# A change to a kernel

A Trainium2 kernel in raw Bass. Each change is traced through the code before it is run; then its result is given, and at the end why.

## The inputs

From the reference program:

~~~python
D_MODEL = 1024
BATCH = 1
SEQ = 256
DEPTH = 1
MIX_WIDTH = D_MODEL
RWKV_WIDTH = MIX_WIDTH // 2
POOL_WIDTH = MIX_WIDTH - RWKV_WIDTH
HEAD_SIZE = 64
N_HEADS = RWKV_WIDTH // HEAD_SIZE
D_DECAY_LORA = max(32, int(round(1.8 * RWKV_WIDTH ** 0.5 / 32)) * 32)
D_AAA_LORA = max(32, int(round(1.8 * RWKV_WIDTH ** 0.5 / 32)) * 32)
D_GATE_LORA = max(32, int(round(0.6 * RWKV_WIDTH ** 0.8 / 32)) * 32)
POOL_WINDOWS = (2, 4, 8, 16)
N_POOL_GROUPS = len(POOL_WINDOWS)
POOL_GROUP = POOL_WIDTH // N_POOL_GROUPS
D_FF = 256 * ((8 * D_MODEL // 3 + 255) // 256)
SPLIT_SIZES = (RWKV_WIDTH, RWKV_WIDTH, RWKV_WIDTH, D_DECAY_LORA, D_AAA_LORA, D_GATE_LORA, POOL_WIDTH)
RWKV_COLS = sum(SPLIT_SIZES[:6])
IN_COLS = sum(SPLIT_SIZES)
RMS_EPS = 1e-6
GN_EPS = 64e-5
L2_EPS = 1e-12
MIX_WIDTH_2 = D_MODEL
HEAD_DIM = 64
SWA_Q_HEADS = 8
SWA_KV_HEADS = 2
SWA_GROUP = SWA_Q_HEADS // SWA_KV_HEADS
WINDOW = 128
BLOCK = 128
DIFF_HEADS = 4
DIFF_VDIM = 2 * HEAD_DIM
Q_BLOCK = 128
def setup_inputs(seed=0):
    out = dict(first_inputs(seed))
    for name, value in second_inputs(seed + 1).items():
        if name != "x":
            out[name + "_2"] = value
    return out
def setup_inputs(seed=0):
    import zlib
    import numpy as np
    out = dict(_drawn_inputs(seed))
    spreads = {}
    factors = {'w_lora_up': 5.965,
     'a0': 3.165,
     'ln_b': 2.758,
     'g_mix_2': 3.094,
     'sinks_2': 8.0,
     'g_diff_2': 5.406,
     'g_cross_2': 8.0,
     'g_mem_2': 8.0,
     'g_mlp_2': 9.703,
     'g_final_2': 7.953}
    for name, (base, spread) in spreads.items():
        noise = np.random.default_rng([zlib.crc32(name.encode()), seed]).standard_normal(out[name].shape)
        drawn = base * np.exp(spread * noise) if base else spread * noise
        out[name] = __import__('jax').numpy.asarray(drawn.astype(out[name].dtype))
    for name, factor in factors.items():
        out[name] = (out[name] * factor).astype(out[name].dtype)
    return out
~~~

## The kernel

This version passes the check below. Parts that the changes do not touch are left out, as marked.

~~~python
import math
from contextlib import ExitStack
import numpy as np
import concourse.bass as bass
from concourse import mybir
F32 = mybir.dt.float32
F32R = mybir.dt.float32r
I32 = mybir.dt.int32
ALU = mybir.AluOpType
ACT = mybir.ActivationFunctionType
AX_X = mybir.AxisListType.X
P = 128
D = 1024
T = 256
NT = T // P
KC = D // P
# ... lines 17 to 19 left out
FC = FF // P
# ... lines 21 to 36 left out
LEAD = 4
# ... lines 38 to 42 left out
B_CKV = B_FFN2 + 3 * FC
N_CKV = 2 * KC
B_WIN2 = B_CKV + N_CKV
N_WIN2 = 18
B_WOUT2 = B_WIN2 + N_WIN2
B_CQ = B_WOUT2 + KC
B_CO = B_CQ + KC
# ... lines 50 to 102 left out
def build(nc, t, out):
    ctx = ExitStack()
    with ctx:
# ... lines 106 to 121 left out
        PS = [ctx.enter_context(nc.psum_tensor(f"ps{i}", [P, 512], F32)) for i in range(8)]
# ... lines 123 to 226 left out
        CK = ar(19456, KC, T)
        CVT = ar(21504, NT, D)
        CLOW = ar(23552, 2, T)
        CTM = ar(24064, 2, T)
        RRB_MEM = ar(18432, T)
# ... lines 232 to 236 left out
        def sems(names):
            return [ctx.enter_context(nc.semaphore(n)) for n in names.split()]
        unit_used, quarter_used, hi_ready, lo_ready = \
            sems("unit_used quarter_used hi_ready lo_ready")
        const_in, table_in, rows_zero, rows_in, first_in, warm_set, mem_in, small_in, gain_in, pos_in = \
            sems("const_in table_in rows_zero rows_in first_in warm_set mem_in small_in gain_in pos_in")
        out_done, = sems("out_done")
        vec_tp, vec_ready, ss, rms, xn, tp, xt_hi = \
            sems("vec_tp vec_ready ss rms xn tp xt_hi")
        xt_ready, x_upd, rrb_mm, rrb_ready, fac_ready = \
            sems("xt_ready x_upd rrb_mm rrb_ready fac_ready")
        g_low, g_raw, g_sum, silu, u_low, u_sum, h_val, h_hi, h_ready = \
            sems("g_low g_raw g_sum silu u_low u_sum h_val h_hi h_ready")
        r_low, r_sum, r_hi, r_ready = \
            sems("r_low r_sum r_hi r_ready")
        w_zero, w_sum, w_lerp, w_mix, lora_act, lora_mm, sw_done, sa_done, cc_ready, k2_ready, pr_ready = \
            sems("w_zero w_sum w_lerp w_mix lora_act lora_mm sw_done sa_done cc_ready k2_ready pr_ready")
        sg_done, sq_ready, ssq_mm, ec_ready, dec_done, kk_ready, bp_ready = \
            sems("sg_done sq_ready ssq_mm ec_ready dec_done kk_ready bp_ready")
        bp_mm, bon_done, tok_mm, tok_ev, nrm_inv, nrm_mm, omk_ready, ec_base = \
            sems("bp_mm bon_done tok_mm tok_ev nrm_inv nrm_mm omk_ready ec_base")
        lk_mm, y_first, x1_mm, x1_ev, mm_mm, mm_ev, mm_ready, t_mm, t_ev, xy_mm, xy_ev, yf_ev, yf_zero = \
            sems("lk_mm y_first x1_mm x1_ev mm_mm mm_ev mm_ready t_mm t_ev xy_mm xy_ev yf_ev yf_zero")
        t6_mm, t6_ev, y12_mm, y12_ev, s_r_mm, s_r_ev, s_u_mm, s_u_ev, s_y_mm, s_y_ev, s_s_mm, s_s_ev = \
            sems("t6_mm t6_ev y12_mm y12_ev s_r_mm s_r_ev s_u_mm s_u_ev s_y_mm s_y_ev s_s_mm s_s_ev")
        mean_mm, gd_ready, var_mm, gn_inv, gn_mm, gn_std, bias_ready, gain_ready, y_val, y_hi, yt_ready = \
            sems("mean_mm gd_ready var_mm gn_inv gn_mm gn_std bias_ready gain_ready y_val y_hi yt_ready")
        pooled, pool_mm, pool_hi = \
            sems("pooled pool_mm pool_hi")
        rope_arg, rope_tab, lam_arg, lam_exp, q_low, q_sum, rope_mm, rope_done = \
            sems("rope_arg rope_tab lam_arg lam_exp q_low q_sum rope_mm rope_done")
        vt_mm, vt_ev, sc_mm, sc_sum, sc_max, sc_exp, p_ready, pt_mm = \
# ... lines 269 to 276 stand in the diff
        block = ctx.enter_context(nc.Block())
        def bc(ap, n):
            return ap.rearrange("p (a b) -> p a b", a=1).broadcast_to([P, n, ap.shape[-1]])
        class Count:
            def __init__(self):
                self.n = 0
            def next(self):
                self.n += 1
                return 1
        RMS_NORMS = (0, 1, 2, 4)
        NTP = {"ffn1": 0, "mix": 1, "ffn2": 2, "mem": 3, "mix2": 4, "cross": 5, "mlp": 6}
        UPD = {"mix": 1, "ffn2": 2, "mix2": 4, "cross": 5, "mlp": 6}
        RRB_N = {"ffn1": 1, "mix": 2, "ffn2": 3, "mem": 4, "mix2": 5}
        JOBS = [("swa", 1, [0, 2]), ("swa", 1, [4, 6]), ("swa", 1, [1, 3]), ("swa", 1, [5, 7]),
                ("swa", 0, [0, 2, 4, 6]), ("swa", 0, [1, 3, 5, 7]),
                ("diff", 1, [0, 2]), ("diff", 1, [1, 3]), ("diff", 1, [4, 6]), ("diff", 1, [5, 7]),
                ("diff", 0, [0, 2, 4, 6]), ("diff", 0, [1, 3, 5, 7])]
        BLOCKS = [[(j, m, kb) for m in range(2) for kb in range(2)] for j in range(4)] + \
                 [[(j, m, 0) for m in range(4)] for j in (4, 5)] + \
                 [[(j, m, kb) for m in range(2) for kb in range(2)] for j in (6, 8)] + \
                 [[(10, m, 0) for m in range(4)]]
        W_BANKS, Q_BANKS, C_BANKS = (4, 5, 2, 3), (4, 5, 0, 1), (4, 5, 6, 7)
# ... lines 299 to 306 left out
        def _(sp):
# ... lines 308 to 354 left out
            for i in range(N_CKV):
                load(B_CKV + i, 0, cols("w_ckv_2", i * P))
# ... lines 357 to 360 left out
            for i in range(KC):
                load(B_CQ + i, 0, cols("w_cq_2", i * P))
# ... lines 363 to 381 left out
        def _(pe):
            def mm(o, st, mv, start=True, stop=True):
                return pe.matmul(o, st, mv, start=start, stop=stop, skip_group_check=True)
            def a_unit(n, dn, bank, after=None):
                pe.wait_ge(lo_ready, n + 1 + dn)
                s = n % RING
                for c in range(KC):
                    if after and c % 2 == 0:
                        pe.wait_ge(xt_ready, 4 * NTP[after] + c // 2 + 1)
                    cs = slice(c * P, (c + 1) * P)
                    mm(bank[:, :], whi[:, s, cs], XT[:, c, :], start=(c == 0), stop=False)
                    last = mm(bank[:, 0:T], wlo[:, s, cs], XT[:, c, 0:T], start=False, stop=(c == KC - 1))
                last.then_inc(unit_used, 1)
            def a_unit_summed(n, bank, after=None):
                pe.wait_ge(lo_ready, n + 1)
                s = n % RING
                for c in range(KC):
                    if after and c % 2 == 0:
                        pe.wait_ge(xt_ready, 4 * NTP[after] + c // 2 + 1)
                    cs = slice(c * P, (c + 1) * P)
                    mm(bank[:, 0:T], whi[:, s, cs], XT[:, c, 0:T], start=(c == 0), stop=False)
                    mm(bank[:, 0:T], whi[:, s, cs], XT[:, c, T:2 * T], start=False, stop=False)
                    last = mm(bank[:, 0:T], wlo[:, s, cs], XT[:, c, 0:T], start=False, stop=(c == KC - 1))
                last.then_inc(unit_used, 1)
# ... lines 406 to 410 left out
            def b_half(n, dn, act, tt, start=False, stop=False):
# ... lines 412 to 418 left out
                if tt == NT - 1:
                    last.then_inc(unit_used, 1)
# ... lines 421 to 438 left out
            def b_last(n, act):
                b_banks(n, act, 0, 2)
                b_banks(n, act, 1, 1).then_inc(unit_used, 1)
            def norm_t(name):
                src = MEMX if name == "mem" else X
                for h in range(2):
                    for tt in range(NT):
                        if name == "mem":
# ... lines 447 to 457 left out
            def ffn(b, f):
                J = FC * f
                def gate_up(j, n, dn=0, dj=0, after=None):
                    if J + j >= 2:
                        pe.wait_ge(h_ready, J + j - 1 + dj)
                    a_unit(b + n, dn, PS[4 + j % 2], after)
                    a_unit(b + n + 1, dn, PS[6 + j % 2])
# ... lines 465 to 482 left out
                if f:
                    pe.wait_ge(h_ready, 2 * FC)
                    norm_t("mem")
                pe.wait_ge(h_ready, J + FC)
                b_last(b + 65, H[:, 21 % 2, :])
            def mix():
# ... lines 489 to 500 left out
                for i in range(N_WIN):
                    if i >= 4:
                        pe.wait_ge(w_sum, i - 3)
                    a_unit_summed(B_WIN + i, PS[W_BANKS[i % 4]], None if i else "mix")
# ... lines 505 to 703 left out
                solved(1)
                variance(0)
                fill_in()
                outputs(1)
                deviations(0)
                fill_in()
                mean(1)
                fill_in()
                variance(1)
                fill_in()
                deviations(1)
                for c in range(4):
                    pe.wait_ge(yt_ready, 4 + 1)
                    if c < 3:
                        b_half(B_WOUT + 4 + c, 0, XT[:, c, :], 0)
                    else:
                        b_banks(B_WOUT + 4 + c, XT[:, c, :], 0, 2)
                for c in range(4):
                    pe.wait_ge(yt_ready, 4 + 2)
                    if c < 3:
                        b_half(B_WOUT + 4 + c, 0, XT[:, c, :], 1)
                    else:
# ... lines 726 to 733 stand in the diff
                        last = pe.transpose(PS[6 + i % 2][:, tt * P:(tt + 1) * P], CTM[:, i % 2, tt * P:(tt + 1) * P],
                                            ident)
                    last.then_inc(ct_mm, 1)
                for i in range(N_CKV):
# ... lines 738 to 745 stand in the diff
                        pe.wait_ge(rrb_ready, RRB_N["mem"])
                        row_scale(PS[6], RRB_N["mix2"])
                    if i - 1 == KC:
                        pe.wait_ge(rrb_ready, RRB_N["mix2"])
                    if i - 1 >= KC:
                        turn_value(i - 1)
                turn_value(N_CKV - 1)
                pe.wait_ge(ct_ev, KC)
                norm_t("mix2")
                n_rope = n_vt = 0
                for i in range(N_WIN2 + 1):
                    if i < N_WIN2:
                        if i >= 4:
                            pe.wait_ge(q_sum, i - 3)
                        a_unit(B_WIN2 + i, 0, PS[Q_BANKS[i % 4]], None if i else "mix2")
                    k = i - 1
                    if k < 0:
                        continue
                    pe.wait_ge(q_sum, k + 1)
                    if k == 5 or k >= 14:
                        if n_vt >= 2:
                            pe.wait_ge(vt_ev, n_vt - 1)
# ... lines 768 to 839 left out
                    o = PS[c // 2][hp, (c % 2) * T:(c % 2 + 1) * T]
                    j, m = 2 * (h % 2) + h // 4, (h // 2) % 2
                    mm(o[:, 0:P], VT2[:, 0, kv], pt(4 + h % 2, h // 2, 0))
                    mm(o[:, P:T], VT2[:, 0, kv], pt(j, m, 0), stop=False)
                    last = mm(o[:, P:T], VT2[:, 1, kv], pt(j, m, 1), start=False)
                    if h % 4 == 3:
                        last.then_inc(pv_mm, 1)
                for n in range(NT):
                    pe.wait_ge(od_norm, n + 1)
                for b in range(2):
                    for h in (2 * b, 2 * b + 1):
                        for n in range(NT):
                            last = pe.transpose(PS[4 + b][:, (h % 2) * T + n * P:(h % 2) * T + (n + 1) * P],
                                                ODN[:, n, h * P:(h + 1) * P], ident)
                    last.then_inc(odt_mm, 1)
                for c in range(KC):
                    pe.wait_ge(yt_ready, N_MIXED + max(4, c + 1))
                    if c < KC - 1:
                        b_unit(B_WOUT2 + c, 0, XT[:, c, :], start=(c == 0))
                    else:
                        b_last(B_WOUT2 + c, XT[:, c, :])
            def cross():
# ... lines 862 to 868 stand in the diff
                for j in range(4):
# ... lines 870 to 881 stand in the diff
                        for n in range(NT):
                            last = mm(PS[4 + h][:, kb * T + n * P:kb * T + (n + 1) * P],
                                      CSC[:, 2 * n + h // 2, (h % 2) * T + kb * P:(h % 2) * T + (kb + 1) * P],
                                      turner(6 + 2 * n + h // 2, h % 2))
                    last.then_inc(pt_mm, 1)
                for h in range(4):
                    pe.wait_ge(pt_ev, 9 + h + 1)
                    for d in range(2):
                        for kb in range(2):
                            last = mm(PS[4 + h][:, d * T:(d + 1) * T], CVT[:, kb, h * 2 * P + d * P:h * 2 * P + (d + 1) * P],
                                      CPT[:, h, kb * T:(kb + 1) * T], start=(kb == 0), stop=(kb == 1))
                    last.then_inc(pv_mm, 1)
                pe.wait_ge(sc_exp, 12 + 4)
                for c in range(KC):
                    pe.wait_ge(yt_ready, N_MIXED + KC + c + 1)
                    if c < KC - 1:
                        b_unit(B_CO + c, 0, XT[:, c, :], start=(c == 0))
                    else:
                        b_last(B_CO + c, XT[:, c, :])
            def mlp():
                def up(j, n, dn=0, dj=0, after=None):
                    if j >= 3:
                        pe.wait_ge(r_ready, j - 2 + dj)
                    a_unit(B_MLP + n, dn, PS[4 + j % 3], after)
# ... lines 906 to 942 left out
        def _(act):
            def split_hi(n, i=None):
                c = 16 * (n // RAW + 1)
                act.wait_ge(raw_full[n % RAW], c if i is None else i * (16 * RING // RAW) + c)
                if n >= RING:
                    act.wait_ge(unit_used, n - RING + 1 if i is None else i * RING + (n - RING + 1))
                act.activation(whi[:, n % RING, :], raw[:, n % RAW, :], ACT.Copy).then_inc(hi_ready, 1)
            splits = Count()
            def split_to(n):
                while splits.n < min(n, N_UNITS):
                    split_hi(splits.n)
                    splits.next()
# ... lines 955 to 968 left out
            def row_scale(dst, bank, q):
                act.wait_ge(rrb_mm, q)
                act.activation(dst, bank[:, 0:T], ACT.Copy).then_inc(rrb_ready, 1)
            def norm_hi(name, gain):
                q = NTP[name]
                for b in range(4):
                    act.wait_ge(tp, 4 * q + b + 1)
                    for c in (2 * b, 2 * b + 1):
                        ins = act.activation(XT[:, c, 0:T], PS[4 + b][:, (c % 2) * T:(c % 2 + 1) * T], ACT.Copy,
# ... lines 978 to 980 left out
            def ffn(b, f):
                J = FC * f
                def chunk(j, i=None):
# ... lines 984 to 993 left out
                    act.wait_ge(unit_used, b + n_gate + 1 + dn)
                    if J + j >= 2:
                        act.wait_ge(g_raw, J + j - 1 + dj)
                    act.activation(GL[:, q, :], PS[4 + q][:, T:2 * T], ACT.Copy).then_inc(g_low, 1)
                    next_split(1)
                    act.wait_ge(unit_used, b + n_up + 1 + dn)
                    if J + j >= 2:
                        act.wait_ge(u_sum, J + j - 1 + dj)
                    act.activation(UL[:, q, :], PS[6 + q][:, T:2 * T], ACT.Copy).then_inc(u_low, 1)
# ... lines 1003 to 1007 left out
                    if j >= 2:
                        act.wait_ge(unit_used, b + 3 * (j - 2) + 4 + 1 + dn)
                    act.activation(H[:, q, 0:T], HS[:, q, :], ACT.Copy).then_inc(h_hi, 1)
                    if j < FC - 1:
                        next_split(2)
                split_to(b + LEAD)
# ... lines 1014 to 1025 left out
                if f:
                    split_to(B_CKV + LEAD)
                    norm_hi("mem", "g_mem_2")
                    norm_sums(3, MEMX, 0)
            def low(i, n, bank, dst, sem_low, sem_sum, base=0):
                split_to(n + LEAD + 1)
                act.wait_ge(unit_used, n + 1)
                if base + i >= 2:
                    act.wait_ge(sem_sum, base + i - 1)
                act.activation(dst[:, i % 2, :], bank[:, T:2 * T], ACT.Copy).then_inc(sem_low, 1)
            def mix():
                def lerp(k):
# ... lines 1038 to 1041 left out
                    act.activation(WDF[:, k % 2, :], WRAW[:, k % 2, 0:T], ACT.Copy, scale=mu).then_inc(w_lerp, 1)
                def lora(f):
# ... lines 1044 to 1048 left out
                    act.activation(GG[:, f, :], gate[:, 0:T], ACT.Copy).then_inc(sg_done, 1)
                def key(f):
                    act.wait_ge(w_mix, 2 + f + 1)
                    act.activation(SQ[:, f, :], PK[:, f, :], ACT.Square, scale=vec("k_k", f)).then_inc(sq_ready, 1)
                    act.activation(KK[:, f, :], PK[:, f, :], ACT.Copy, scale=vec("k_k", f)).then_inc(ec_base, 1)
# ... lines 1054 to 1059 left out
                for i in range(N_WIN):
                    split_to(B_WIN + i + LEAD + 1)
                    if 1 <= i <= 14:
                        lerp(i - 1)
                    if i == 2:
# ... lines 1065 to 1067 left out
                        act.activation(LW[32:64, :], LBUF[32:64, 0, :], ACT.Copy).then_inc(lora_act, 1)
# ... lines 1069 to 1084 left out
                for b, dst in enumerate((VTOK[:, 0, :], VTOK[:, 1, :], BTOK, KTOK)):
                    act.wait_ge(tok_mm, b + 1)
                    act.activation(dst, PS[(2, 3, 6, 7)[b]][:, :], ACT.Copy).then_inc(tok_ev, 1)
                def four(cols):
                    return cols.rearrange("p (a b) -> p a b", a=4)
                for p in range(2):
                    for i in range(2):
# ... lines 1092 to 1094 left out
                        act.activation(XY[:, f, 0:T], PS[2 * f][:, 0:T], ACT.Copy).then_inc(x1_ev, 1)
                    for i in range(2):
# ... lines 1097 to 1099 left out
                        for hh in range(2):
                            act.activation(MM[:, f, hh, :, :], four(PS[2 * f + hh][:, :]), ACT.Copy).then_inc(mm_ev, 1)
                for k in range(1, 6):
                    for p in range(2):
                        for i, f in enumerate(PAIRS[p]):
                            act.wait_ge(xy_mm, 2 * (k - 1) + p + 1)
                            if k < 5:
                                act.activation(XY[:, f, :], PS[2 * f + 1][:, :], ACT.Copy).then_inc(xy_ev, 1)
                            else:
                                act.activation(YZ[f // 2][TOP, 4 * (f % 2):4 * (f % 2) + 4, TOP],
                                               four(PS[2 * f + 1][TOP, T:2 * T]), ACT.Copy)
                                act.activation(XY[TOP, f, 0:T], PS[2 * f + 1][TOP, 0:T], ACT.Copy).then_inc(xy_ev, 1)
                    if k == 1:
                        split_to(B_WOUT + RING)
                    if k == 3:
                        act.wait_ge(bias_ready, 1)
                        for f in range(NF):
                            ins = act.activation(GG[:, f, :], GG[:, f, :], ACT.Copy, scale=vec("ln_w", f))
                        ins.then_inc(gain_ready, 1)
                for g in range(2):
                    act.wait_ge(t6_mm, g + 1)
                    act.activation(TP[BOTTOM, 2 * g:2 * g + 2, :], PS[4 + 2 * g][BOTTOM, :].rearrange("p (a b) -> p a b",
                        a=2), ACT.Copy).then_inc(t6_ev, 1)
                for g in range(NF):
                    act.wait_ge(pool_mm, g // 2 + 1)
                    act.activation(XT[:, 4 + g, 0:T], PS[2 * (g // 2)][:, (g % 2) * T:(g % 2 + 1) * T], ACT.Copy,
                                   scale=vec("pool_scale", g)).then_inc(pool_hi, 1)
                for g in range(2):
                    act.wait_ge(y12_mm, g + 1)
                    act.activation(YZ[g][TOP, :, BOTTOM], PS[1 + 2 * g][TOP, :].rearrange("p (a b) -> p a b", a=8),
                                   ACT.Copy).then_inc(y12_ev, 1)
                def outward(c):
                    act.wait_ge(s_y_mm, c + 1)
                    act.activation(YO[:, :, c * P:(c + 1) * P], four(PS[7][:, :]), ACT.Copy).then_inc(s_y_ev, 1)
                def deviation(c):
                    act.wait_ge(var_mm, c + 1)
                    act.activation(GVR[0:8, c, :], PS[6 - 2 * c][0:8, 0:P], ACT.Sqrt, scale=1.0 / 64,
                                   bias=con("eps_group", 8)).then_inc(gn_std, 1)
                def upper(c):
                    act.wait_ge(y_val, c + 1)
                    act.activation(XT[:, 0:4, c * P:(c + 1) * P], YO[:, :, c * P:(c + 1) * P], ACT.Copy).then_inc(y_hi, 1)
                for c in range(NT):
                    act.wait_ge(s_r_mm, c + 1)
                    act.activation(RU[c][:, 0, :], PS[4][:, :], ACT.Copy).then_inc(s_r_ev, 1)
                    act.wait_ge(s_u_mm, c + 1)
                    act.activation(RU[c][:, 1, :], PS[5][:, :], ACT.Copy).then_inc(s_u_ev, 1)
                    if c:
                        split_to(B_WOUT + RING + 1)
                        deviation(0)
                    outward(c)
                upper(0)
                split_to(B_WOUT + RING + 2)
                deviation(1)
                upper(1)
                for c in range(2, LEAD + 1 + KC - RING - 1):
                    split_to(B_WOUT + RING + c + 1)
            def attention():
# ... lines 1157 to 1163 stand in the diff
                        row_scale(RRB_ATT, PS[6], RRB_N["mix2"])
                    if i - 2 >= KC:
                        value(i - 2)
                for i in (N_CKV - 2, N_CKV - 1):
                    value(i)
                norm_hi("mix2", "g_mix_2")
                n_vt = 0
                for i in range(N_WIN2 + 1):
                    if i < N_WIN2:
                        low(i, B_WIN2 + i, PS[Q_BANKS[i % 4]], CLOW, q_low, q_sum)
                    if i == 1:
                        act.wait_ge(lam_arg, 1)
                        act.activation(LEXP, LDOT, ACT.Exp).then_inc(lam_exp, 1)
                    k = i - 1
                    if k == 5 or k >= 14:
                        act.wait_ge(vt_mm, n_vt + 1)
                        for tt in range(NT):
                            ins = act.activation(VT2[:, tt, n_vt * P:(n_vt + 1) * P],
                                                 PS[7 - 4 * (n_vt % 2)][:, tt * P:(tt + 1) * P], ACT.Copy,
                                                 scale=RR[:, tt:tt + 1])
                        ins.then_inc(vt_ev, 1)
                        n_vt += 1
                split_to(B_WOUT2 + RING)
# ... lines 1187 to 1201 left out
                def turned(k):
                    act.wait_ge(pt_mm, k + 1)
                    act.activation(PTS[:, GROUPS[k], :], PS[4 + k % 4][:, :], ACT.Copy).then_inc(pt_ev, 1)
# ... lines 1205 to 1222 left out
                act.activation(ODS, ODS, ACT.Sqrt, scale=1.0 / P, bias=con("eps_block")).then_inc(od_std, 1)
                for c in range(4):
                    act.wait_ge(pv_mm, 2 + c // 2 + 1)
                    ins = act.activation(XT[:, c, 0:T], PS[c // 2][:, (c % 2) * T:(c % 2 + 1) * T], ACT.Copy)
                    if c % 2:
                        ins.then_inc(o_hi, 1)
                for h in range(4):
                    act.wait_ge(odt_mm, h // 2 + 1)
                    ins = act.activation(XT[:, 4 + h, 0:T], PS[4 + h // 2][:, (h % 2) * T:(h % 2 + 1) * T], ACT.Copy,
                        scale=GD8)
                    if h % 2:
                        ins.then_inc(o_hi, 1)
                for c in range(KC - 1):
                    split_to(B_WOUT2 + c + LEAD + 1)
            def value(i):
                k = i - KC
                act.wait_ge(ct_mm, k + 1)
                for tt in range(NT):
                    ins = act.activation(CVT[:, tt, k * P:(k + 1) * P], PS[6 + i % 2][:, tt * P:(tt + 1) * P], ACT.Copy,
                                         scale=RMEM[:, tt:tt + 1])
                ins.then_inc(ct_ev, 1)
            def cross():
# ... lines 1245 to 1251 stand in the diff
                for j in range(4):
                    act.wait_ge(sc_max, 12 + j + 1)
                    for m in range(2):
                        e, q = CSC[:, j, m * T:(m + 1) * T], 2 * j + m
                        ins = act.activation(e, PS[j][:, m * T:(m + 1) * T], ACT.Exp, scale=RQ16[:, j // 2:j // 2 + 1],
                                             bias=CNM[:, q:q + 1], accum_out=CSUM[:, q:q + 1])
                        if m:
                            ins.then_inc(sc_exp, 1)
                for h in range(4):
                    act.wait_ge(pt_mm, 9 + h + 1)
                    act.activation(CPT[:, h, :], PS[4 + h][:, :], ACT.Copy).then_inc(pt_ev, 1)
                for h in range(4):
                    act.wait_ge(pv_mm, 4 + h + 1)
                    for d in range(2):
                        ins = act.activation(XT[:, 2 * h + d, 0:T], PS[4 + h][:, d * T:(d + 1) * T], ACT.Copy)
                        if d:
                            ins.then_inc(o_hi, 1)
                for c in range(KC - 1):
                    split_to(B_CO + c + LEAD + 1)
            def mlp():
                def chunk(j, i=None):
                    dj, dn = (0, 0) if i is None else (i * 3, i * 6)
                    q = j % 3
                    def next_split(k):
                        n = B_MLP + 2 * j + LEAD + k
# ... lines 1277 to 1279 left out
                    act.wait_ge(unit_used, B_MLP + max(0, 2 * j - 1) + 1 + dn)
                    if j >= 3:
                        act.wait_ge(r_sum, j - 2 + dj)
                    act.activation(UL[:, q, :], PS[4 + q][:, T:2 * T], ACT.Copy).then_inc(r_low, 1)
                    act.wait_ge(h_val, 2 * FC + j + 1 + dj)
                    if j >= 3:
                        act.wait_ge(unit_used, B_MLP + 2 * (j - 3) + 2 + 1 + dn)
                    act.activation(H[:, q, 0:T], HS[:, q, :], ACT.Copy).then_inc(r_hi, 1)
                    next_split(1)
                split_to(B_MLP + LEAD)
# ... lines 1290 to 1302 left out
            split_to(1)
# ... lines 1304 to 1311 left out
            split_to(B_WIN + LEAD)
# ... lines 1313 to 1316 left out
            split_to(B_FFN2 + LEAD)
# ... lines 1318 to 1324 left out
        def _(dve):
            own = Count()
            add, sub, mul, mx, mn = ALU.add, ALU.subtract, ALU.mult, ALU.max, ALU.min
            def split_lo(n, i=None):
                dve.wait_ge(hi_ready, n + 1 if i is None else i * RING + (n + 1))
                if n >= RING:
                    dve.wait_ge(unit_used, n - RING + 1 if i is None else i * RING + (n - RING + 1))
# ... lines 1332 to 1334 left out
            def split_to(n):
                while splits.n < min(n, N_UNITS):
                    split_lo(splits.n)
                    splits.next()
# ... lines 1339 to 1375 left out
            def update_x(nth, end, scale=0):
                if scale:
                    dve.wait_ge(fac_ready, scale)
                for k in range(4):
                    if k < 3:
                        dve.wait_ge(quarter_used, 3 * (nth - 1) + k + 1)
                    else:
                        dve.wait_ge(unit_used, end)
                    tt = k // 2
                    xs = X[:, tt, (k % 2) * 512:(k % 2 + 1) * 512]
                    if scale:
                        dve.scalar_tensor_tensor(xs, PS[k][:, :], RFAC[:, tt:tt + 1], xs, mul, add).then_inc(x_upd, 1)
                    else:
                        dve.tensor_tensor(xs, PS[k][:, :], xs, add).then_inc(x_upd, 1)
            def angles(k, turn):
                C1, big = 6.28125, 12582912.0
                C2 = float(np.float32(2 * math.pi - C1))
                dve.tensor_scalar(RA[k], ANG, 1.0 / (2 * math.pi), turn, mul, add).then_inc(own_dve, own.next())
                dve.wait_ge(own_dve, own.n)
                dve.tensor_scalar(RA[k], RA[k], big, -big, add, add).then_inc(own_dve, own.next())
                dve.wait_ge(own_dve, own.n)
                dve.scalar_tensor_tensor(RA[2 + k], RA[k], -C1, ANG, mul, add).then_inc(own_dve, own.next())
                dve.wait_ge(own_dve, own.n)
                dve.scalar_tensor_tensor(RA[2 + k], RA[k], -C2, RA[2 + k], mul, add).then_inc(own_dve, own.next())
                dve.wait_ge(own_dve, own.n)
                dve.tensor_scalar(RA[k], RA[2 + k], turn * 2 * math.pi, 3.1415925, add, mn).then_inc(own_dve, own.next())
# ... lines 1402 to 1404 left out
            def position_part(part):
# ... lines 1406 to 1416 left out
                else:
                    for k in range(2):
# ... lines 1419 to 1422 left out
                        ins = dve.tensor_reduce(LDOT[:, k:k + 1], LAMV[:, 4, :], AX_X, add)
# ... lines 1424 to 1428 left out
            def ffn(b, f):
                J = FC * f
                def chunk(j, i=None):
# ... lines 1432 to 1443 left out
                    dve.tensor_tensor(GS[:, q, :], PS[4 + q][:, 0:T], GL[:, q, :], add).then_inc(g_raw, 1)
# ... lines 1445 to 1448 left out
                    dve.tensor_tensor(US[:, q, :], PS[6 + q][:, 0:T], UL[:, q, :], add).then_inc(u_sum, 1)
# ... lines 1450 to 1458 left out
                split_to(b + LEAD)
# ... lines 1460 to 1479 left out
                if f:
                    split_to(B_CKV + LEAD)
                    norm_lo("mem", "g_mem_2")
                update_x(2 * f + 1, b + 66, f + 1)
            def mix():
                CC8 = CC.rearrange("p f (c s) -> p (f c) s", c=2)
                ka, mu = VEC_ROWS["k_a"], VEC_ROWS["mu_shift"]
                dve.tensor_scalar(OMK, VEC[:, ka:ka + NF], -1.0, 1.0, mul, add).then_inc(omk_ready, 1)
                dve.tensor_scalar(OMM, VEC[:, mu:mu + 14], -1.0, 1.0, mul, add).then_inc(own_dve, own.next())
                def shift(k):
# ... lines 1490 to 1492 left out
                    dve.scalar_tensor_tensor(dst, WRAW[:, k % 2, 1:T + 1], rest_mu, WDF[:, k % 2, :], mul,
                                             add).then_inc(w_mix, 1)
                def decay(f):
                    dve.wait_ge(sw_done, f + 1)
                    for c in range(NT):
                        cs = slice(c * P, (c + 1) * P)
                        dve.tensor_tensor_scan(CC[:, f, cs], SW[:, f, cs], SW[:, f, cs], 0.0, add, mx).then_inc(own_dve, own.next())
# ... lines 1500 to 1521 left out
                for i in range(N_WIN):
                    split_to(B_WIN + i + LEAD + 1)
                    dve.wait_ge(unit_used, B_WIN + i + 1)
# ... lines 1525 to 1537 left out
                    if i == 10:
                        dve.wait_ge(cc_ready, NF)
                        dve.tensor_tensor(FAC, CC[:, :, P - 1], CM.rearrange("p (f c) -> p f c", c=2)[:, :, 1],
                                          add).then_inc(ec_ready, 1)
# ... lines 1542 to 1572 left out
                def window_sum(k):
# ... lines 1574 to 1580 left out
                    dve.tensor_tensor(dst, src[:, :, 2 * n - 1:], src[:, :, n - 1:PAD + T - n],
                                      add).then_inc(own_dve, own.next())
# ... lines 1583 to 1597 left out
                def strict(n):
# ... lines 1599 to 1605 left out
                    dve.tensor_tensor(ULK[:, f, :, 0:2, :], ULK[:, f, :, 0:2, :], one, add).then_inc(own_dve, own.next())
# ... lines 1607 to 1633 left out
                split_to(B_WOUT + RING)
                for k in range(2, 6):
# ... lines 1636 to 1646 left out
                    if k == 2:
                        dve.wait_ge(sg_done, NF)
                        for f in range(NF):
                            ins = dve.scalar_tensor_tensor(BON[:, f, :], BON[:, f, :], vec("ln_b", f), GG[:, f, :], add, mul)
# ... lines 1651 to 1659 left out
                def centre(c):
                    yo = YO[:, :, c * P:(c + 1) * P]
                    dve.wait_ge(mean_mm, c + 1)
                    dve.scalar_tensor_tensor(yo, four(PS[6 - 2 * c][:, :]), -1.0 / 64, yo, mul, add).then_inc(own_dve, own.next())
# ... lines 1664 to 1673 left out
                def finish(c):
# ... lines 1675 to 1679 left out
                    dve.tensor_tensor(yo, yo, BON[:, :, c * P:(c + 1) * P], add).then_inc(y_val, 1)
# ... lines 1681 to 1686 left out
                dve.wait_ge(dec_done, 4)
                dve.wait_ge(pool_mm, 2)
                for f in range(NF):
                    ins = dve.scalar_tensor_tensor(STB[:, f, :], PS[6][:, f * P:(f + 1) * P], FAC[:, f:f + 1], con("blk"),
                                                   mul, mul)
                ins.then_inc(s_s_ev, 1)
                centre(0)
                invert(0)
                split_to(B_WOUT + RING + 1)
                finish(0)
                centre(1)
                lower(0)
                split_to(B_WOUT + RING + 2)
                invert(1)
                finish(1)
                lower(1)
                for c in range(2, LEAD + 1 + KC - RING - 1):
                    split_to(B_WOUT + RING + c + 1)
                update_x(2, B_WOUT + KC)
            def attention():
                norm_scale(3, nth=RRB_N["mem"], rr=RMEM)
                dve.wait_ge(gain_in, 16)
# ... lines 1709 to 1725 stand in the diff
                dve.wait_ge(rrb_ready, RRB_N["mix2"])
                dve.wait_ge(lam_arg, 1)
                n_rope = 0
                for i in range(N_WIN2 + 1):
                    if i < N_WIN2:
                        split_to(B_WIN2 + i + LEAD + 1)
                        dve.wait_ge(q_low, i + 1)
                        dve.tensor_tensor(QKV[:, i, :], PS[Q_BANKS[i % 4]][:, 0:T], CLOW[:, i % 2, :],
                            add).then_inc(q_sum, 1)
                    k = i - 1
                    if k >= 0 and k != 5 and k < 14:
                        if n_rope == 0:
                            dve.wait_ge(rope_tab, 2)
                            dve.tensor_tensor(RC, RC, RRB_ATT, mul).then_inc(own_dve, own.next())
                            dve.tensor_tensor(RSN, RSN, RRB_ATT, mul).then_inc(own_dve, own.next())
                            dve.wait_ge(lam_exp, 1)
                            dve.tensor_tensor(NLAM, LEXP[:, 1:2], LEXP[:, 0:1], sub).then_inc(own_dve,
                                own.next())
                            dve.wait_ge(own_dve, own.n)
                            dve.tensor_scalar(NLAM, NLAM, -LAM_INIT, None, add).then_inc(own_dve, own.next())
                        dve.wait_ge(rope_mm, n_rope + 1)
                        dve.wait_ge(q_sum, k + 1)
# ... lines 1748 to 1752 left out
                        dve.tensor_tensor(QKV[:, k, :], RT[:, 0, :], RT[:, 1, :], add).then_inc(rope_done, 1)
# ... lines 1754 to 1756 left out
                split_to(B_WOUT2 + RING)
                dve.tensor_scalar(NSNK, SNK, -1.0, None, mul).then_inc(own_dve, own.next())
                def maxima(k):
# ... lines 1760 to 1766 left out
                    if n and kind == "swa":
                        a = CONST_COLS["prev"][0]
                        dve.scalar_tensor_tensor(s, ps, 0.125, bc(CON[:, a:a + 2 * P], m), mul,
                            add).then_inc(sc_sum, 1)
                    elif n:
                        dve.tensor_scalar(s[:, :, 0:P], ps[:, :, 0:P], 0.125, None, mul).then_inc(own_dve,
                            own.next())
                        dve.scalar_tensor_tensor(s[:, :, P:], ps[:, :, P:], 0.125, bc(con("diag"), m), mul,
                            add).then_inc(sc_sum, 1)
                    else:
                        dve.scalar_tensor_tensor(s, ps, 0.125, bc(con("diag"), m), mul, add).then_inc(sc_sum, 1)
                    dve.wait_ge(sc_sum, k + 1)
                    dve.wait_ge(own_dve, own.n)
                    if kind == "swa":
# ... lines 1781 to 1785 left out
                        dve.tensor_tensor(ESK[:, q], SNK[:, h], NMX[:, q], add).then_inc(sc_max, 1)
                    else:
                        dve.tensor_reduce(NMX[:, q], s, AX_X, mx, negate=True).then_inc(sc_max, 1)
                def invert_sums(k):
# ... lines 1790 to 1794 left out
                    if kind == "swa":
                        dve.tensor_tensor(SUM[:, q], SUM[:, q], ESK[:, q], add).then_inc(own_dve, own.next())
# ... lines 1797 to 1804 left out
                    maxima(k)
                    if k:
                        invert_sums(k - 1)
                invert_sums(11)
                dve.wait_ge(od_std, 1)
                dve.reciprocal(ODR, ODS).then_inc(own_dve, own.next())
                dve.wait_ge(own_dve, own.n)
                for n in range(NT):
                    dve.tensor_tensor(ODN[:, n, :].rearrange("p (a b) -> p a b", a=4),
                                      PS[2 + n][:, :].rearrange("p (a b) -> p a b", a=4),
                                      each(ODR[:, 4 * n:4 * n + 4]), mul).then_inc(od_norm, 1)
                for c in range(4):
                    dve.wait_ge(o_hi, c // 2 + 1)
                    rest(c, PS[c // 2][:, (c % 2) * T:(c % 2 + 1) * T]).then_inc(yt_ready, 1)
                for h in range(4):
                    dve.wait_ge(o_hi, 2 + h // 2 + 1)
                    rest(4 + h, PS[4 + h // 2][:, (h % 2) * T:(h % 2 + 1) * T], GD8).then_inc(yt_ready, 1)
                for c in range(KC - 1):
                    split_to(B_WOUT2 + c + LEAD + 1)
                update_x(4, B_WOUT2 + KC)
            def cross():
                norm_lo("cross", "g_cross_2")
# ... lines 1827 to 1833 stand in the diff
                        norm_scale(6)
                        dve.tensor_scalar(RQ16, RR, 1.0 / 16, None, mul).then_inc(own_dve, own.next())
                        dve.wait_ge(own_dve, own.n)
                split_to(B_CO + RING)
                def maxima(j):
                    dve.wait_ge(sc_mm, 12 + j + 1)
                    q = slice(2 * j, 2 * j + 2)
                    dve.tensor_reduce(CNM[:, q], PS[j][:, :].rearrange("p (m k) -> p m k", m=2), AX_X,
                                      mx).then_inc(own_dve, own.next())
                    dve.wait_ge(own_dve, own.n)
                    dve.tensor_scalar(CNM[:, q], CNM[:, q], RQ16[:, j // 2:j // 2 + 1], -1.0, mul, mul).then_inc(sc_max, 1)
                def normalise(j):
                    q = slice(2 * j, 2 * j + 2)
                    dve.wait_ge(sc_exp, 12 + j + 1)
                    dve.reciprocal(CREC[:, q], CSUM[:, q]).then_inc(own_dve, own.next())
                    dve.wait_ge(own_dve, own.n)
                    dve.tensor_tensor(turner(6 + j, 0, 2).rearrange("p (a b) -> p a b", a=2), bc(ident, 2),
                                      each(CREC[:, q]), mul).then_inc(cp_ready, 1)
                for j in range(4):
                    maxima(j)
                    if j:
                        normalise(j - 1)
# ... lines 1856 to 1860 left out
                for c in range(KC - 1):
                    split_to(B_CO + c + LEAD + 1)
                update_x(5, B_CO + KC)
            def mlp():
                def chunk(j, i=None):
                    dj = 0 if i is None else i * 3
                    q = j % 3
                    def next_split(k):
                        n = B_MLP + 2 * j + LEAD + k
# ... lines 1870 to 1873 left out
                    dve.tensor_tensor(US[:, q, :], PS[4 + q][:, 0:T], UL[:, q, :], add).then_inc(r_sum, 1)
# ... lines 1875 to 1881 left out
                split_to(B_MLP + LEAD)
# ... lines 1883 to 1894 left out
            split_to(1)
# ... lines 1896 to 1900 left out
            split_to(B_WIN + LEAD)
# ... lines 1902 to 1904 left out
            split_to(B_FFN2 + LEAD)
# ... lines 1906 to 1914 left out
        def _(pool):
# ... lines 1916 to 1932 left out
            for k in range(4):
                step = -(-(N_CONST - N_FIRST) // 4)
                a, e = N_FIRST + k * step, min(N_CONST, N_FIRST + (k + 1) * step)
                pool.wait_ge(unit_used, 8 + 6 * k)
# ... lines 1937 to 1981 left out
~~~

## The check

Each version is built for the chip and then run in the instruction-level simulator with its race detector on. The run must end, and the outputs must be finite and agree with the reference within bounds. A version can fail by a data race, a semaphore race, a deadlock, NaN or inf, wrong values, a read of memory that it has not written, or a refusal by the build. The simulator fills memory that was never written with NaN and refuses most reads of bytes that still belong to an earlier tile.

## Change 1, to the kernel above

~~~diff
--- before.py
+++ after.py
@@ -269,8 +269,8 @@
             sems("vt_mm vt_ev sc_mm sc_sum sc_max sc_exp p_ready pt_mm")
         pt_ev, pv_mm, o_hi, rec_ready, cp_ready, od_ss, od_std, od_norm, odt_mm = \
             sems("pt_ev pv_mm o_hi rec_ready cp_ready od_ss od_std od_norm odt_mm")
-        c_low, c_sum, ct_mm, ct_ev = \
-            sems("c_low c_sum ct_mm ct_ev")
+        c_low, c_sum, ct_mm, ct_ev, v_sum = \
+            sems("c_low c_sum ct_mm ct_ev v_sum")
         own_dve, = sems("own_dve")
         x_in = [ctx.enter_context(nc.semaphore(f"x_in{i}")) for i in range(NT)]
         raw_full = [ctx.enter_context(nc.semaphore(f"raw_full{i}")) for i in range(RAW)]
@@ -726,8 +726,8 @@
                         b_banks(B_WOUT + 4 + c, XT[:, c, :], 1, 1).then_inc(unit_used, 1)
             def attention():
                 def turn_value(i):
-                    pe.wait_ge(c_sum, i + 1)
                     k = i - KC
+                    pe.wait_ge(v_sum, k + 1)
                     if k >= 2:
                         pe.wait_ge(ct_ev, k - 1)
                     for tt in range(NT):
@@ -738,8 +738,8 @@
                     if i == 2:
                         pe.wait_ge(x_upd, 4 * 3)
                     if i >= 4:
-                        pe.wait_ge(c_sum, i - 3)
-                    a_unit(B_CKV + i, 0, PS[Q_BANKS[i % 4]], None if i else "mem")
+                        pe.wait_ge(*((c_sum, i - 3) if i - 4 < KC else (v_sum, i - 3 - KC)))
+                    a_unit_summed(B_CKV + i, PS[Q_BANKS[i % 4]], None if i else "mem")
                     if i == 1:
                         row_scale(PS[6], RRB_N["mem"])
                     if i == 5:
@@ -862,7 +862,7 @@
                 norm_t("cross")
                 for i in range(KC):
                     if i >= 4:
-                        pe.wait_ge(c_sum, N_CKV + i - 3)
+                        pe.wait_ge(c_sum, KC + i - 3)
                     a_unit(B_CQ + i, 0, PS[C_BANKS[i % 4]], None if i else "cross")
                     if i == 0:
                         pe.wait_ge(x_upd, 4 * 5)
@@ -870,12 +870,12 @@
                     n = j // 2
                     for m in range(2):
                         h = 2 * (j % 2) + m
-                        pe.wait_ge(c_sum, N_CKV + 2 * h + 2)
+                        pe.wait_ge(c_sum, KC + 2 * h + 2)
                         for k in range(2):
                             last = mm(PS[j][:, m * T:(m + 1) * T], CQ[:, 2 * h + k, n * P:(n + 1) * P],
                                       CK[:, 2 * h + k, :], start=(k == 0), stop=(k == 1))
                     last.then_inc(sc_mm, 1)
-                pe.wait_ge(c_sum, N_CKV + KC)
+                pe.wait_ge(c_sum, KC + KC)
                 for h in range(4):
                     pe.wait_ge(cp_ready, 3 + h // 2)
                     for kb in range(2):
@@ -1157,7 +1157,13 @@
                 row_scale(RRB_MEM, PS[6], RRB_N["mem"])
                 norm_sums(4, X, 3)
                 for i in range(N_CKV):
-                    low(i, B_CKV + i, PS[Q_BANKS[i % 4]], CLOW, c_low, c_sum)
+                    split_to(B_CKV + i + LEAD + 1)
+                    k = i - KC
+                    if k >= 0:
+                        act.wait_ge(unit_used, B_CKV + i + 1)
+                        if k >= 2:
+                            act.wait_ge(ct_mm, k - 1)
+                        act.activation(CTM[:, i % 2, :], PS[Q_BANKS[i % 4]][:, 0:T], ACT.Copy).then_inc(v_sum, 1)
                     if i == 2:
                         norm_sums(5, X, 4)
                     if i == 5:
@@ -1245,7 +1251,7 @@
                 norm_hi("cross", "g_cross_2")
                 split_to(B_CQ + LEAD)
                 for i in range(KC):
-                    low(i, B_CQ + i, PS[C_BANKS[i % 4]], CLOW, c_low, c_sum, N_CKV)
+                    low(i, B_CQ + i, PS[C_BANKS[i % 4]], CLOW, c_low, c_sum, KC)
                     if i == 0:
                         norm_sums(6, X, 5)
                 split_to(B_CO + RING)
@@ -1709,17 +1715,11 @@
                 norm_in_place(4)
                 for i in range(N_CKV):
                     split_to(B_CKV + i + LEAD + 1)
-                    dve.wait_ge(c_low, i + 1)
-                    k = i - KC
-                    if k >= 2:
-                        dve.wait_ge(ct_mm, k - 1)
-                    dve.tensor_tensor(CK[:, i, :] if k < 0 else CTM[:, i % 2, :], PS[Q_BANKS[i % 4]][:, 0:T],
-                        CLOW[:, i % 2, :], add).then_inc(c_sum, 1)
-                    if k < 0:
+                    if i < KC:
                         if i == 0:
                             dve.wait_ge(rrb_ready, RRB_N["mem"])
-                        dve.wait_ge(c_sum, i + 1)
-                        dve.tensor_tensor(CK[:, i, :], CK[:, i, :], RRB_MEM, mul).then_inc(own_dve, own.next())
+                        dve.wait_ge(unit_used, B_CKV + i + 1)
+                        dve.tensor_tensor(CK[:, i, :], PS[Q_BANKS[i % 4]][:, 0:T], RRB_MEM, mul).then_inc(c_sum, 1)
                     if i == 2:
                         norm_scale(5, nth=RRB_N["mix2"])
                 norm_lo("mix2", "g_mix_2")
@@ -1827,7 +1827,7 @@
                 split_to(B_CQ + LEAD)
                 for i in range(KC):
                     split_to(B_CQ + i + LEAD + 1)
-                    dve.wait_ge(c_low, N_CKV + i + 1)
+                    dve.wait_ge(c_low, i + 1)
                     dve.tensor_tensor(CQ[:, i, :], PS[C_BANKS[i % 4]][:, 0:T], CLOW[:, i % 2, :],
                         add).then_inc(c_sum, 1)
                     if i == 2:
~~~

### Trace

1. Hunks in order.
- Semaphore list: `v_sum` is added.
- PE `turn_value`: waits `v_sum >= k + 1` instead of `c_sum >= i + 1`, before the transpose of `CTM[:, i % 2]` into PS[6 + i % 2].
- PE CKV loop: the bank reuse wait is split between `c_sum` and `v_sum`; `a_unit` becomes `a_unit_summed` on banks 4, 5, 0, 1.
- PE cross: `c_sum` bases go from `N_CKV` (16) to `KC` (8), in three places.
- ACT CKV loop: `low` is gone. ACT keeps the split and, for i >= 8, copies PSUM to `CTM` and increments `v_sum`.
- ACT cross: the base of `low` becomes KC.
- DVE CKV loop: one multiply PSUM x `RRB_MEM` into `CK` for i < 8, incrementing `c_sum`; nothing but splits for i >= 8, apart from the `norm_scale(5)` at i = 2.
- DVE cross: `c_low` is waited at i + 1.

2. Semaphore space. The printed lists plus `x_in` come to 137 with `v_sum`; `raw_full` adds RAW more, a small ring. The Trainium skill gives 256 on the core, of which some are reserved, so the allocation should still fit.

3. Arithmetic of the unit. `a_unit` puts whi·XT over 512 columns, so columns 0:T hold whi·hi and T:2T hold whi·lo, and adds wlo·hi to 0:T. `a_unit_summed` adds whi·hi, whi·lo (`XT[:, c, T:2 * T]`) and wlo·hi all in 0:T. Its value equals the former bank-plus-CLOW sum. `start=(c == 0)` sits only on the first matmul, and no other group is open in that bank, so the cleared bits hurt nothing. Its single `unit_used` increment is kept, and with dn = 0 its `lo_ready` wait is identical.

4. Is each bank drained before PE refills it? i = 4: `c_sum >= 1`, unit 0. i = 11: i - 4 = 7 < 8, `c_sum >= 8`, unit 7. i = 12: `v_sum >= 1`, unit 8 (k = 0). i = 15: `v_sum >= 4`, unit 11. Every wait names exactly the former tenant's reader. After the loop, `turn_value(15)` waits `v_sum >= 8`, which covers units 12 to 15 before `norm_t("mix2")` touches the upper banks; the DVE reads were already covered by `c_sum >= 8` at i = 11.

5. Is each bank full before it is read? DVE waits `unit_used, B_CKV + i + 1` before reading; ACT waits the same value. The increment is on the unit's last matmul, and the skill's TensorE page states that matmuls complete in program order. Each bank now has one reader, ACT or DVE, so no ACT/DVE pair meets in a bank.

6. CTM reuse. ACT at i = 10 (k = 2) waits `ct_mm >= 1`, the transpose of k = 0 from slot 0; at i = 15 (k = 7) it waits `ct_mm >= 6`, the transpose of k = 5 from slot 1. PE reads slot k only after `v_sum >= k + 1`. Slots 0 and 1 are first written at i = 8 and 9, before their first reads.

7. CTM now has a new writer: could ACT overwrite an older buffer that shares the arena while DVE still uses it? ACT's first write follows unit 8, which PE issues only after `c_sum >= 5`. That is past all DVE work before CK[4], including `norm_in_place(4)` and the ffn, and past all earlier PE work. Old tenants are finished on that chain.

8. CK. DVE waits `rrb_ready >= 4` at i = 0 before the first read of `RRB_MEM`, and the wait stands before the new multiply. One PSUM input and one SBUF input is legal for VectorE. The old read-after-write pair on CK is gone along with its wait. ACT's `row_scale(RRB_MEM, ...)` comes after its ffn work in queue order, so the lost `c_low` wait is replaced for earlier ACT accesses. The later ACT work, `norm_sums(4)`, feeds `norm_in_place(4)`; the helper bodies are left out, but these calls are unchanged.

9. ACT no longer waits on `c_sum` in this loop; does anything rest on that? `norm_sums(5, X, 4)` at i = 2 has its own argument 4, in line with `norm_in_place(4)` as the fourth x update; its body is left out. `value(8)` reads RMEM, written by DVE `norm_scale(3)`: ACT waits `ct_mm >= 1`, and PE passed `c_sum >= 6` before that transpose. RRB_ATT at i = 5 is written after `rrb_mm >= 5`. ACT's splits still wait for `raw_full` and for the ring's `unit_used`, so running ahead is bounded.

10. Deadlock at the start. ACT sits in `row_scale(RRB_MEM)` until PE has done unit 1 and its own row_scale. Unit 1 needs `lo_ready` B_CKV + 2, and both splitters reached B_CKV + 4 in ffn. Then unit 4 waits for CK[0], which needs unit 0 and `rrb_ready`, both available. At i = 5 ACT waits for PE's mix2 row_scale after unit 5; that unit needs `c_sum >= 2` and splits DVE makes by i = 1, whose `hi_ready` ACT has already given. No loop forms.

11. Deadlock in the value part. PE i = 9 issues unit 9, then turn 8 on `v_sum >= 1` (ACT i = 8). ACT i = 10 needs unit 10 and `ct_mm >= 1`, then evacuates value 8. PE i = 11 turns k = 2 on `v_sum >= 3` and `ct_ev >= 1`, both from ACT i = 10. ACT i = 15 waits unit 15 and `ct_mm >= 6`; PE turns k = 5 at i = 14. The tail `value(14)`, `value(15)` meets PE's k = 6 at i = 15 and the final k = 7, which needs `ct_ev >= 6` from value(13) at ACT i = 15. The order is acyclic.

12. Cross counts. `c_sum` is 8 after CKV and 16 after CQ. PE waits 8 + i - 3 for bank reuse: i = 4 gives 9 (CQ 0), i = 7 gives 12 (CQ 3). Scores for h = 3 wait 8 + 8 = 16; the final wait is 16. `c_low` now starts from 0 in cross, and DVE waits 1 to 8. `low` with base 8: i = 2 waits `c_sum >= 9`, the read of slot 0 by CQ 0; i = 7 waits 14, CQ 5. At i = 0 and 1 the waits 7 and 8 are already met, as 15 and 16 were. The last WIN2 reads of CLOW precede through the PE waits on `q_sum` in attention and the later `tp` waits in `norm_hi("cross")`.

13. CLOW is unused in CKV, so its first attention write is WIN2's i = 0, after `norm_hi("mix2")`, whose `tp` waits follow `v_sum >= 8` and `c_sum >= 8` on PE. That is later than before, and its DVE readers wait on `q_low`.

14. Weighing: no fault was found in values, banks or counts. The riskiest new access is ACT's write of `CTM`, closed by `act.wait_ge(ct_mm, k - 1)` for reuse and by PE's `v_sum` wait for its reader. Remaining doubt lies in helper bodies left out. The forecast is a pass.

Verdict before the run: it passes the check (chance of passing: 92 in 100).

### Result

The version passed the check. It also gave the right result on a Trainium2 chip.

## Why change 1 passed

A near version failed with a semaphore race:

~~~text
SemaphoreRace: Activation (I-5021) increments semaphore 231:c_sum from 8 to 9 and is not ordered after PE (I-2693)'s wait for it >= 6, which can be met by DVE (I-6692) (incremented it to 6) and also by this update: on hardware the wait may pass after either.
~~~

From that version to this one:

~~~diff
--- before.py
+++ after.py
@@ -270,6 +270,6 @@
         pt_ev, pv_mm, o_hi, rec_ready, cp_ready, od_ss, od_std, od_norm, odt_mm = \
             sems("pt_ev pv_mm o_hi rec_ready cp_ready od_ss od_std od_norm odt_mm")
-        c_low, c_sum, ct_mm, ct_ev = \
-            sems("c_low c_sum ct_mm ct_ev")
+        c_low, c_sum, ct_mm, ct_ev, v_sum = \
+            sems("c_low c_sum ct_mm ct_ev v_sum")
         own_dve, = sems("own_dve")
         x_in = [ctx.enter_context(nc.semaphore(f"x_in{i}")) for i in range(NT)]
@@ -727,6 +727,6 @@
             def attention():
                 def turn_value(i):
-                    pe.wait_ge(c_sum, i + 1)
                     k = i - KC
+                    pe.wait_ge(v_sum, k + 1)
                     if k >= 2:
                         pe.wait_ge(ct_ev, k - 1)
@@ -739,5 +739,5 @@
                         pe.wait_ge(x_upd, 4 * 3)
                     if i >= 4:
-                        pe.wait_ge(c_sum, i - 3)
+                        pe.wait_ge(*((c_sum, i - 3) if i - 4 < KC else (v_sum, i - 3 - KC)))
                     a_unit_summed(B_CKV + i, PS[Q_BANKS[i % 4]], None if i else "mem")
                     if i == 1:
@@ -863,5 +863,5 @@
                 for i in range(KC):
                     if i >= 4:
-                        pe.wait_ge(c_sum, N_CKV + i - 3)
+                        pe.wait_ge(c_sum, KC + i - 3)
                     a_unit(B_CQ + i, 0, PS[C_BANKS[i % 4]], None if i else "cross")
                     if i == 0:
@@ -871,10 +871,10 @@
                     for m in range(2):
                         h = 2 * (j % 2) + m
-                        pe.wait_ge(c_sum, N_CKV + 2 * h + 2)
+                        pe.wait_ge(c_sum, KC + 2 * h + 2)
                         for k in range(2):
                             last = mm(PS[j][:, m * T:(m + 1) * T], CQ[:, 2 * h + k, n * P:(n + 1) * P],
                                       CK[:, 2 * h + k, :], start=(k == 0), stop=(k == 1))
                     last.then_inc(sc_mm, 1)
-                pe.wait_ge(c_sum, N_CKV + KC)
+                pe.wait_ge(c_sum, KC + KC)
                 for h in range(4):
                     pe.wait_ge(cp_ready, 3 + h // 2)
@@ -1164,5 +1164,5 @@
                         if k >= 2:
                             act.wait_ge(ct_mm, k - 1)
-                        act.activation(CTM[:, i % 2, :], PS[Q_BANKS[i % 4]][:, 0:T], ACT.Copy).then_inc(c_sum, 1)
+                        act.activation(CTM[:, i % 2, :], PS[Q_BANKS[i % 4]][:, 0:T], ACT.Copy).then_inc(v_sum, 1)
                     if i == 2:
                         norm_sums(5, X, 4)
@@ -1252,5 +1252,5 @@
                 split_to(B_CQ + LEAD)
                 for i in range(KC):
-                    low(i, B_CQ + i, PS[C_BANKS[i % 4]], CLOW, c_low, c_sum, N_CKV)
+                    low(i, B_CQ + i, PS[C_BANKS[i % 4]], CLOW, c_low, c_sum, KC)
                     if i == 0:
                         norm_sums(6, X, 5)
~~~

The easiest place to break was the bank-reuse wait in PE's CKV loop, because the drain of these banks is now split. DVE drains units 0 to 7 and ACT drains units 8 to 15.

The near version let both engines increment `c_sum`. At i = 9 PE waited for `i - 3`, that is 6, before overwriting bank 5. This is likely the wait in the message. DVE's sixth multiply was meant to meet it. ACT's first CTM copy waits only for `unit_used, B_CKV + i + 1`, and PE issues unit 8 after `c_sum >= 5`. ACT could therefore supply the sixth count while DVE still read unit 5 in bank 5. PE's write would then collide with or spoil that read (chip effect not run).

Here ACT ends its copy with `.then_inc(v_sum, 1)`. PE waits on `(c_sum, i - 3) if i - 4 < KC else (v_sum, i - 3 - KC)`, and `turn_value` waits for `v_sum, k + 1`. Only DVE increments `c_sum` in CKV and CQ, so a value of 6 can only mean CK[5] was written. The cross waits are rebased from `N_CKV` to `KC` because `c_sum` now ends CKV at 8.

The rule comes from the message: a wait must not be meetable by an uncounted increment that is ordered neither after it nor after the increments that it counts.

The trace in hindsight. The forecast was right. Step 4 came nearest: it tied each reuse wait to the former tenant's reader. It never asked which engines increment `c_sum`, and step 14 weighed only "values, banks or counts", so the semaphore race was closed in effect but not by argument.
Step 2 is false in "come to 137": the printed lists, `own_dve` and the two `x_in` make 138.
Step 5 is false in "Each bank now has one reader": bank 4 is read by DVE for units 0 and 4 and by ACT for units 8 and 12. One reader holds per unit.
Steps 8 and 9 leaned on left-out helper bodies; "the fourth x update" was a guess. The result settles those doubts and the deadlock questions of steps 10 and 11 for the tested run.

To carry over. When part of a loop's draining moves to another engine, list every engine that increments each semaphore, and check whether the new engine's increment can meet a wait meant for the old one. If it moves to its own semaphore, rebase every later count on the old one.
